# A change to a kernel

A Trainium2 kernel in raw Bass. Each change is traced through the code before it is run; then its result is given, and at the end why.

## The inputs

From the reference program:

~~~python
D_MODEL = 2048
BATCH = 1
SEQ = 256
DEPTH = 1
DEC_BATCH = 8
DEC_SEQ = 8
PAST_LEN = 256
PAGE_SIZE = 128
HEAD_DIM = 128
NSA_HEADS = 8
NSA_KV_HEADS = 2
NSA_GROUP = NSA_HEADS // NSA_KV_HEADS
CMP_LEN = 32
CMP_STRIDE = 16
SEL_BLOCK = 64
SEL_TOP_N = 16
WINDOW = 512
FORCE_BONUS = 1.0e4
MOBA_HEADS = 4
MOBA_BLOCK = 256
MOBA_TOP_K = 3
MEM_HEADS = 4
N_MEM = 256
NSA_Q_BLOCK = 64
MOBA_Q_BLOCK = 32
NSA_WIDTH = NSA_HEADS * HEAD_DIM
NSA_KV_WIDTH = NSA_KV_HEADS * HEAD_DIM
MOBA_WIDTH = MOBA_HEADS * HEAD_DIM
MEM_WIDTH = MEM_HEADS * HEAD_DIM
N_BRANCH = 3
IN_SPLITS = (NSA_WIDTH, 2 * NSA_KV_WIDTH, 2 * NSA_KV_WIDTH, 2 * NSA_KV_WIDTH, 3 * NSA_HEADS, NSA_WIDTH,
             MOBA_WIDTH, 2 * MOBA_WIDTH, MOBA_WIDTH, MEM_WIDTH, MEM_WIDTH, N_BRANCH * D_MODEL)
IN_WIDTH = sum(IN_SPLITS)
RMS_EPS = 1e-6
NEG_INF = -1e30
kernel_name = 'hybrid_nsa_moba_memory_step'
_drawn_inputs = setup_inputs
def setup_inputs(seed: int = 0) -> dict:
    key = jax.random.key(seed)
    ks = jax.random.split(key, 24)
    f32 = jnp.float32
    n_pages = PAST_LEN // PAGE_SIZE
    n_pool = (5 * DEC_BATCH * n_pages + 3) // 4
    win_rows = min(WINDOW, PAST_LEN)
    def nrm(k, shape, scale):
        return jax.random.normal(k, shape, f32) * scale
    page_table = jax.random.permutation(ks[0], n_pool)[:DEC_BATCH * n_pages].reshape(DEC_BATCH, n_pages).astype(jnp.int32)
    return {
        'x_prompt': nrm(ks[1], (BATCH, SEQ, D_MODEL), 1.0),
        'x_sample': nrm(ks[2], (DEC_BATCH, DEC_SEQ, D_MODEL), 1.0),
        'cache_cmp_kv': nrm(ks[3], (DEPTH, n_pool, PAGE_SIZE, 2, NSA_KV_HEADS, HEAD_DIM), 1.0),
        'cache_sel_kv': nrm(ks[4], (DEPTH, n_pool, PAGE_SIZE, 2, NSA_KV_HEADS, HEAD_DIM), 1.0),
        'cache_moba_kv': nrm(ks[5], (DEPTH, n_pool, PAGE_SIZE, 2, MOBA_HEADS, HEAD_DIM), 1.0),
        'cache_win_kv': nrm(ks[6], (DEPTH, DEC_BATCH, win_rows, 2, NSA_KV_HEADS, HEAD_DIM), 1.0),
        'cache_mem_kv': nrm(ks[7], (DEPTH, DEC_BATCH, N_MEM, 2, MEM_HEADS, HEAD_DIM), 1.0),
        'page_table': page_table,
        'mem_prompt': nrm(ks[8], (BATCH, N_MEM, D_MODEL), 1.0),
        'norm_g': 1.0 + nrm(ks[9], (DEPTH, D_MODEL), 0.1),
        'w_in': nrm(ks[10], (DEPTH, D_MODEL, IN_WIDTH), D_MODEL ** -0.5),
        'phi_pos': nrm(ks[11], (DEPTH, 2, CMP_LEN, HEAD_DIM), 0.1),
        'phi_w1': nrm(ks[12], (DEPTH, 2, CMP_LEN, HEAD_DIM, HEAD_DIM), (CMP_LEN * HEAD_DIM) ** -0.5),
        'phi_w2': nrm(ks[13], (DEPTH, 2, HEAD_DIM, HEAD_DIM), HEAD_DIM ** -0.5),
        'mem_norm_g': 1.0 + nrm(ks[14], (DEPTH, D_MODEL), 0.1),
        'w_mem_kv': nrm(ks[15], (DEPTH, D_MODEL, 2 * MEM_WIDTH), D_MODEL ** -0.5),
        'w_br_nsa': nrm(ks[16], (DEPTH, NSA_WIDTH, D_MODEL), NSA_WIDTH ** -0.5),
        'w_br_moba': nrm(ks[17], (DEPTH, MOBA_WIDTH, D_MODEL), MOBA_WIDTH ** -0.5),
        'w_br_mem': nrm(ks[18], (DEPTH, MEM_WIDTH, D_MODEL), MEM_WIDTH ** -0.5),
        'w_out': nrm(ks[19], (DEPTH, D_MODEL, D_MODEL), D_MODEL ** -0.5),
        'final_norm_g': 1.0 + nrm(ks[20], (D_MODEL,), 0.1),
    }
def setup_inputs(seed=0):
    import zlib
    import numpy as np
    out = dict(_drawn_inputs(seed))
    spreads = {}
    factors = {'phi_pos': 5.805}
    for name, (base, spread) in spreads.items():
        noise = np.random.default_rng([zlib.crc32(name.encode()), seed]).standard_normal(out[name].shape)
        drawn = base * np.exp(spread * noise) if base else spread * noise
        out[name] = jnp.asarray(drawn.astype(out[name].dtype))
    for name, factor in factors.items():
        out[name] = (out[name] * factor).astype(out[name].dtype)
    return out
~~~

## The kernel

This version passes the check below. Parts that the changes do not touch are left out, as marked.

~~~python
import numpy as np
import concourse.bass as bass
from concourse import mybir
from contextlib import ExitStack
P = 128
D_MODEL, SEQ, DEC_BATCH, DEC_SEQ, PAST, PAGE = 2048, 256, 8, 8, 256, 128
HD, NSA_H, GROUPS, MOBA_H, MEM_H, N_MEM = 128, 8, 2, 4, 4, 256
REP = NSA_H // GROUPS
CMP_LEN, CMP_STRIDE = 32, 16
N_CMP = SEQ // CMP_STRIDE - 1
EPS = 1e-6
NEG = -1e30
KB = D_MODEL // P
N_SMP = DEC_BATCH * DEC_SEQ
TOK = SEQ + N_SMP
HEADS = NSA_H + MOBA_H + MEM_H
PAGES = PAST // PAGE
KEYS_S = PAST + DEC_SEQ
SEQS = DEC_BATCH + 1
SCALE = HD ** -0.5
W_CMP, W_SEL, W_WIN, W_GN = 1024, 1536, 2048, 2560
W_ZN, W_QB, W_KB, W_ZB, W_QM, W_ZM, W_GM = 2584, 3608, 4120, 5144, 5656, 6168, 6680
NG = 3 * NSA_H
J_K, J_MEM, J_CMP, J_Q, J_PHI, J_V, J_Z, J_G0, J_MRG, J_OUT, J_END = 0, 4, 8, 10, 16, 20, 24, 32, 40, 64, 72
NGP = 32
FIRST_SEQS = 5
HALF = TOK // 2
OUT_PARTS = ((0, 0, 2), (0, 2, 6), (0, 6, 8), (0, 8, 12), (0, 12, 16), (1, 0, 4), (1, 4, 8), (1, 8, 12), (1, 12, 14), (1, 14, 16))
HEAD = ((0, 1), (1, 2), (2, 4), (4, 7), (7, 10), (10, 13), (13, 16))
# ... lines 30 to 32 left out
ALU = mybir.AluOpType
ACT = mybir.ActivationFunctionType
AX = mybir.AxisListType.X
class Chain:
    def __init__(self, eng, sem):
        self.eng, self.sem, self.n, self.reg, self.per, self.at = eng, sem, 0, None, 0, 0
    def loop(self, reg, per):
        self.reg, self.per, self.at = reg, per, 0
    def end(self, trips):
        assert self.at == self.per, ("chain", self.at, self.per)
        self.n += self.per * trips
        self.reg, self.at = None, 0
    def add(self, ins):
        self.at += 1
        ins.then_inc(self.sem, 1)
        return self.n + self.at if self.reg is None else self.reg * self.per + (self.n + self.at)
    def wait(self, mark):
        self.eng.wait_ge(self.sem, mark)
    def link(self, ins):
        self.wait(self.add(ins))
    def settle(self):
        self.n, self.at = self.n + self.at, 0
def build(nc, A):
    ctx = ExitStack()
    with ctx:
        def sem(name):
            return ctx.enter_context(nc.semaphore(name))
        BASE = 16512
        LIMIT = 229344
        ctx.enter_context(nc.sbuf_tensor("arena", [P, (LIMIT - BASE) // 4 - 64], f32))
        top = [BASE]
        def at(name, shape, dt, offset):
            size = 4 * int(np.prod(shape[1:]))
            assert offset % 32 == 0 and offset + size <= LIMIT - 64, (name, offset, size)
            return nc.alloc_sbuf_tensor_at(name, shape, dt, offset=offset)
        def fixed(name, shape, dt=f32):
            t = at(name, shape, dt, top[0])
            top[0] += -(-4 * int(np.prod(shape[1:])) // 32) * 32
            return t
        raw = fixed("raw", [P, 2, KB, P])
        w_hi = fixed("w_hi", [P, 2, KB, P], f32r)
        w_lo = fixed("w_lo", [P, 2, KB, P], f32r)
        h_hi = fixed("h_hi", [P, KB, TOK], f32r)
        h_lo = fixed("h_lo", [P, KB, TOK], f32r)
# ... lines 77 to 99 left out
        F = top[0]
        Z_, O_, Q_, K_, V_, G_ = F, F + 20480, F + 40960, F + 61440, F + 81920, F + 94208
        x_t = at("x_t", [P, KB, TOK], f32, Z_)
# ... lines 103 to 179 left out
        y_last = fixed("y_last", [P, 4, HALF])
        y_sum = fixed("y_sum", [P, 2, HALF])
        y_diag = fixed("y_diag", [P, 2, P])
        bank = [ctx.enter_context(nc.psum_tensor(f"bank{n}", [P, 512], f32)) for n in range(8)]
        W, (S0, S1, S2, P0, P1, OB) = bank[:2], bank[2:]
        gate_dram = nc.dram_tensor("gate_scratch", [N_SMP, NG], f32, kind="Internal").ap()
        vnew_dram = nc.dram_tensor("vnew_scratch", [N_SMP, 8 * P], f32, kind="Internal").ap()
        def two(name):
            return [sem(f"{name}{u}") for u in range(2)]
        raw_ready, hi_ready, lo_ready, mm_done, w_free = [two(n) for n in ("raw_ready", "hi_ready", "lo_ready", "mm_done", "w_free")]
        v_out, g12_rdy = two("v_out"), two("g12_rdy")
        m_in, next_in = [[sem(f"{name}{n}") for n in range(4)] for name in ("m_in", "next_in")]
        x_in, first_in, second_in = [[sem(f"{name}{n}") for n in range(len(HEAD))] for name in ("x_in", "first_in", "second_in")]
        v_raw_in = [sem(f"v_raw_in{n}") for n in range(4)]
        v_hi_rdy, v_lo_rdy = sem("v_hi_rdy"), sem("v_lo_rdy")
        (gains_in, ones_rdy, first_gd, second_hi, second_lo, next_hi, next_lo, x_squared, m_squared, x_summed, m_summed, ss_done, rms_v, rms_r, hi_x, lo_x, hi_m, lo_m, gn_in, gn_rdy, gn_done, gn_copied,
         consts_in, g_turned, g_tanh, g_rows, pages_in, cmp_in, cmp_in2, c_hi_rdy, c_lo_rdy, c_half, mem_back, pos_in, own_cmp, hid_x, hid_e, hid_rdy, kc_done,
         kc_rdy, im_v, im_r, im_rdy, v_turned, v_rows_rdy, kv_out, gate_wr, gate_rd, vnew_wr, win_wr) = [sem(n) for n in (
             "gains_in ones_rdy first_gd second_hi second_lo next_hi next_lo x_squared m_squared x_summed m_summed ss_done rms_v rms_r hi_x lo_x hi_m lo_m gn_in gn_rdy gn_done gn_copied "
             "consts_in g_turned g_tanh g_rows pages_in cmp_in cmp_in2 c_hi_rdy c_lo_rdy c_half mem_back pos_in own_cmp hid_x hid_e hid_rdy kc_done "
             "kc_rdy im_v im_r im_rdy v_turned v_rows_rdy kv_out gate_wr gate_rd vnew_wr win_wr").split()]
        (s_ready, vc_rdy, max_rdy, exp_done, p_ready, pt_ready, pt_copied, o_ready, o_copied, z_rdy, z_tanh, z_done, g0_rdy,
         smp_saved, pt_win_copied) = [sem(n) for n in ("s_ready vc_rdy max_rdy exp_done p_ready pt_ready pt_copied o_ready "
                                        "o_copied z_rdy z_tanh z_done g0_rdy smp_saved pt_win_copied").split()]
        (b_staged, kt_in, vs_in, bs_ready, bvc_rdy, bmax_rdy, bexp_done, bp_ready, bpt_ready, bpt_copied, brow_ready,
         brow_copied, bo_ready, bo_copied, pad_zero, new_zero, pc_zero, pb_zero, bias_in) = [
            sem(n) for n in ("b_staged kt_in vs_in bs_ready bvc_rdy bmax_rdy bexp_done bp_ready bpt_ready bpt_copied "
                             "brow_ready brow_copied bo_ready bo_copied pad_zero new_zero pc_zero pb_zero bias_in").split()]
        (oz_rdy, oz_hi_rdy, oz_lo_rdy, mrg_rdy, mrg_hi_rdy, mrg_lo_rdy, y_in, y_sums, y_half, y_put, y_pres, y_squared, y_ssd, y_v, y_r, y_turned, y_inv, y_gained, y_rdy, y_wr) = [
            sem(n) for n in ("oz_rdy oz_hi_rdy oz_lo_rdy mrg_rdy mrg_hi_rdy mrg_lo_rdy y_in y_sums y_half y_put y_pres y_squared y_ssd y_v y_r "
                             "y_turned y_inv y_gained y_rdy y_wr").split()]
        dve_chain = sem("dve_chain")
        carrier = sem("carrier")
        block = ctx.enter_context(nc.Block())
        def one(t, idx, n=TOK, first=0):
            return t[:, bass.ds(idx, 1), first:first + n].rearrange("p a c -> p (a c)")
        def positions(half):
            return slice(0, CMP_STRIDE) if half is None else slice(half * CMP_STRIDE // 2, (half + 1) * CMP_STRIDE // 2)
        def raw_blocks(c, q0, q1, half):
            return cmp_t[:, c, q0:q1, :].rearrange("p q (g s n) -> p (q g) s n", g=PAGES, s=CMP_STRIDE)[:, :, positions(half), :]
        def low_blocks(c, q0, q1, half):
            return c_lo[:, c, q0:q1, :].rearrange("p q (g s n) -> p (q g) s n", g=PAGES, s=CMP_STRIDE)[:, :, positions(half), :]
        def high_blocks(q0, q1, half):
            return c_hi[:, positions(half), q0 * CMP_STRIDE:q1 * CMP_STRIDE].rearrange("p s (q n) -> p q s n", n=PAGE // CMP_STRIDE)
        def cross_rows(i, q):
            flat = p_x[:].rearrange("p q n -> p (q n)")
            if i >= MOBA_H:
                return p_x[:, q, :]
            return flat[:, P:3 * P] if q else flat[:, 0:P]
        @block.sync
        def _(sp):
            def weight_tile(u, j):
                sp.wait_ge(lo_ready[u], j + 1)
                sp.dma_start(raw[:, u, :, :].rearrange("p k c -> p (k c)"),
                             A["stream"][bass.ds(j * 2 + u, 1), :, :].rearrange("a p c -> p (a c)")
                             ).then_inc(raw_ready[u], 16)
            def weight_tiles(j0, j1):
                with sp.Fori(j0, j1) as j:
                    for u in range(2):
                        weight_tile(u, j)
            def memory_rows(n):
                sp.dma_start(m_t[:, 4 * n:4 * n + 4, :], A["m_t"][:, 4 * n:4 * n + 4, :]).then_inc(m_in[n], 16)
            def page_of(b, n):
                return sp.value_load(pages[0:1, b * PAGES + n:b * PAGES + n + 1], min_val=0, max_val=A["n_pool"] - 1)
            def compression_page(b, n):
                page = page_of(b, n)
                for c in range(2):
                    sp.dma_start(cmp_t[:, c, 2 * b:2 * b + 2, n * PAGE:(n + 1) * PAGE],
                                 A["cmp_pages"][bass.ds(page, 1), c, :, :, :].rearrange("a p g r -> p (a g) r")).then_inc(cmp_in if b < FIRST_SEQS else cmp_in2, 16)
            for u in range(2):
                sp.sem_inc(raw_ready[u], 16)
            for n, (k0, k1) in enumerate(HEAD):
                sp.dma_start(raw_a[:, k0:k1, :].rearrange("p k c -> p (k c)"), A["stream"][0, :, k0 * P:k1 * P]).then_inc(first_in[n], 16)
                sp.dma_start(raw[:, 1, k0:k1, :].rearrange("p k c -> p (k c)"), A["stream"][1, :, k0 * P:k1 * P]).then_inc(second_in[n], 16)
            for n in range(4):
                sp.dma_start(raw[:, 0, 4 * n:4 * n + 4, :].rearrange("p k c -> p (k c)"),
# ... lines 256 to 266 left out
            for u in range(2):
                sp.wait_ge(mm_done[u], J_MEM + 5)
            sp.wait_ge(pages_in, 16)
            for b in range(DEC_BATCH):
# ... lines 271 to 282 left out
            def load_keys(b):
                for n in range(PAGES):
                    page = page_of(b, n)
                    sp.dma_start(kt_nsa[:, 0:2, n * PAGE:(n + 1) * PAGE],
                                 A["sel_k"][bass.ds(page, 1)].rearrange("a p g r -> p (a g) r")).then_inc(kt_in, 16)
                    sp.dma_start(kt_moba[:, :, n * PAGE:(n + 1) * PAGE],
                                 A["moba_k"][bass.ds(page, 1)].rearrange("a p g r -> p (a g) r")).then_inc(kt_in, 16)
                sp.dma_start(kt_nsa[:, 2:4, 0:PAST], A["win_k"][b]).then_inc(kt_in, 16)
                sp.dma_start(kt_mem[:], A["mem_k"][b]).then_inc(kt_in, 16)
            def load_values(b):
                for n in range(PAGES):
                    page = page_of(b, n)
                    sp.dma_start(vs_sel[:, n, :], A["sel_v"][bass.ds(page, 1)].rearrange("a p c -> p (a c)")).then_inc(vs_in, 16)
                    sp.dma_start(vs_moba[:, n, :], A["moba_v"][bass.ds(page, 1)].rearrange("a p c -> p (a c)")).then_inc(vs_in, 16)
                sp.dma_start(vs_win[:], A["win_v"][b].rearrange("n p c -> p n c")).then_inc(vs_in, 16)
                sp.dma_start(vs_mem[:], A["mem_v"][b].rearrange("n p c -> p n c")).then_inc(vs_in, 16)
                sp.dma_start(vs_new[0:DEC_SEQ, :], vnew_dram[b * DEC_SEQ:(b + 1) * DEC_SEQ, :]).then_inc(vs_in, 16)
# ... lines 300 to 331 left out
        def _(pool):
# ... lines 333 to 336 left out
            pool.dma_start(fold[:], A["fold"]).then_inc(gn_in, 16)
            pool.wait_ge(mm_done[1], 4)
            pool.dma_start(pages[:], A["page_table"]).then_inc(pages_in, 16)
            for dst, name in ((w_phi2, "phi_w2"), (dist, "dist"), (mask_cmp, "mask_cmp"),
# ... lines 341 to 355 left out
            for u in range(2):
                pool.wait_ge(mm_done[u], J_MEM + 5)
            pool.dma_start(cmp_t[:, :, 2 * SEQS, :], A["phi_pos"]).then_inc(pos_in, 16)
            for u in range(2):
# ... lines 360 to 389 left out
            for n in range(DEC_BATCH):
                pool.wait_ge(mm_done[1], J_MRG + 2 * n + 2)
                pool.dma_start(A["win_old"][n], A["cache_win"][n]).then_inc(win_wr, 16)
            for u in range(2):
                pool.wait_ge(mm_done[u], J_OUT + 1)
            pool.dma_start(y_t[:], A["x_t"]).then_inc(y_in, 16)
            pool.wait_ge(mrg_rdy, KB)
            nc.gpsimd.memset(y_ss[:], 0.0).then_inc(y_sums, 1)
# ... lines 398 to 408 left out
        def _(act):
            def split_hi(u, j):
                act.wait_ge(raw_ready[u], j * 16 + 16)
                act.wait_ge(mm_done[u], j + 1)
                nc.scalar.activation(w_hi[:, u], raw[:, u], ACT.Copy).then_inc(hi_ready[u], 1)
            act.sem_inc(v_rows_rdy, 2)
            act.dma_start(gains[:], A["gains"]).then_inc(gains_in, 16)
            def tokens(n):
                k0, k1 = HEAD[n]
                act.dma_start(x_t[:, k0:k1, :], A["x_t"][:, k0:k1, :]).then_inc(x_in[n], 16)
            for n in range(4):
                tokens(n)
            def high_part(hi, x, gain, k0, k1, done):
                for kb in range(k0, k1):
                    nc.scalar.activation(hi[:, kb, :], x[:, kb, :], ACT.Identity, scale=gains[:, gain, kb:kb + 1]).then_inc(done, 1)
            def square(sq, x, n, done):
                nc.scalar.activation(sq[:, 4 * n:4 * n + 4], x[:, 4 * n:4 * n + 4], ACT.Square).then_inc(done, 1)
            act.wait_ge(ones_rdy, 1)
            nc.scalar.activation(st[:, 15:16], ones[:, 0:1], ACT.Identity)
            act.wait_ge(gains_in, 16)
            def second_high(n):
                k0, k1 = HEAD[n]
                act.wait_ge(second_in[n], 16)
                nc.scalar.activation(w_hi[:, 1, k0:k1], raw[:, 1, k0:k1], ACT.Copy).then_inc(second_hi, 1)
            def next_high(n):
                act.wait_ge(next_in[n], 16)
                nc.scalar.activation(w_hi[:, 0, 4 * n:4 * n + 4], raw[:, 0, 4 * n:4 * n + 4], ACT.Copy).then_inc(next_hi, 1)
            for n, (k0, k1) in enumerate(HEAD):
                second_high(n)
                act.wait_ge(x_in[n], 16)
                high_part(h_hi, x_t, 0, k0, k1, hi_x)
                if 0 < n < 4:
                    tokens(n + 3)
            act.sem_inc(hi_ready[1], 1)
            for n in range(4):
                next_high(n)
            act.sem_inc(hi_ready[0], 1)
            square(x_sq, x_t, 0, x_squared)
            square(x_sq, x_t, 1, x_squared)
            split_hi(1, 1)
            square(x_sq, x_t, 2, x_squared)
            square(x_sq, x_t, 3, x_squared)
            split_hi(0, 2)
            act.wait_ge(lo_x, KB)
            act.wait_ge(gn_done, 1)
            act.wait_ge(x_squared, 4)
            for n in range(2):
                act.wait_ge(m_in[n], 16)
                square(m_sq, m_t, n, m_squared)
            split_hi(1, 2)
            act.wait_ge(rms_v, 1)
            nc.scalar.activation(inv[:], rt[:, 0, :], ACT.Sqrt).then_inc(rms_r, 1)
            for n in range(2, 4):
                act.wait_ge(m_in[n], 16)
                square(m_sq, m_t, n, m_squared)
            act.wait_ge(x_summed, 5)
            high_part(m_hi, m_t, 1, 0, 4, hi_m)
            split_hi(0, 3)
            high_part(m_hi, m_t, 1, 4, 16, hi_m)
            split_hi(1, 3)
            for u in range(2):
                split_hi(u, J_MEM)
            act.wait_ge(rms_v, 2)
            nc.scalar.activation(inv_m[:], rt[:, 0, 0:N_MEM], ACT.Sqrt).then_inc(rms_r, 1)
            act.wait_ge(im_v, 1)
            nc.scalar.activation(st[:, 10:12], st[:, 8:10], ACT.Sqrt).then_inc(im_r, 1)
# ... lines 475 to 477 left out
            def turned_v(u, n, idx, m, new):
                act.wait_ge(v_turned, n - 3)
                tb = (P0, P1)[u]
                nc.scalar.activation(v_new[64:P, bass.ds(new, 1), :].rearrange("p a c -> p (a c)"),
                                     tb[64:P, 256:384], ACT.Copy)
                nc.scalar.activation(v_rows[:, :, bass.ds(idx * P, P)],
                                     tb[:, 0:256].rearrange("p (n d) -> p n d", n=2), ACT.Copy).then_inc(v_rows_rdy, 1)
                act.dma_start(A["kv_out"][bass.ds(m + 12, 1)].rearrange("a p c -> p (a c)"), v_tmp[:, u, :]).then_inc(v_out[u], 16)
            with act.Fori(0, 2) as k:
# ... lines 487 to 492 left out
            for n in range(2):
                act.wait_ge(mm_done[n], J_MEM + 5)
            for n in range(2):
                nc.scalar.activation(mem_rows[:, n, :], (S2, OB)[n][:], ACT.Copy, scale=st[:, 10 + n:11 + n]).then_inc(v_rows_rdy, 2)
            act.wait_ge(v_rows_rdy, 2 + 4)
            for n in range(2):
# ... lines 499 to 503 left out
            def cmp_high(c, q0, q1, half=None):
                src, dst = raw_blocks(c, q0, q1, half), high_blocks(q0, q1, half)
                nc.scalar.activation(dst, src, ACT.Copy).then_inc(c_hi_rdy, 1)
            act.wait_ge(cmp_in, 16 * PAGES * 2 * FIRST_SEQS)
            cmp_high(0, 0, 2 * FIRST_SEQS)
# ... lines 509 to 516 left out
            def hidden_tanh(c):
                act.wait_ge(hid_x, c + 1)
                nc.scalar.activation(he[:, c, 0:270], hx[:, c, 0:270], ACT.Tanh, scale=0.5).then_inc(hid_e, 1)
# ... lines 520 to 536 left out
            def value_pair(k):
                for u in range(2):
                    split_hi(u, k + (J_V + 1))
                for u in range(2):
                    turned_v(u, k * 2 + (4 + u), k * 2 + u, k * 2 + u, k * 2 + u)
            def softmax_rows(p, n, bias):
                nc.scalar.activation(p, p, ACT.Exp, bias=bias, accum_out=sums[:, n:n + 1]).then_inc(exp_done, 1)
# ... lines 544 to 558 left out
            def sample_exps(b):
                act.wait_ge(bmax_rdy, b * 3 + 1)
                nc.scalar.activation(pb_nsa[:, 0:KEYS_S], pb_nsa[:, 0:KEYS_S], ACT.Exp, bias=nmx[:, 0:1], accum_out=sums[:, 0:1]).then_inc(bexp_done, 1)
                nc.scalar.activation(pb_nsa[0:64, 288:288 + N_CMP], S0[0:64, 272:272 + N_CMP], ACT.Exp, bias=nmx[0:64, 1:2],
                                     accum_out=sums[0:64, 1:2]).then_inc(bexp_done, 1)
                act.wait_ge(bmax_rdy, b * 3 + 2)
                nc.scalar.activation(pb_moba[:, 0:KEYS_S], pb_moba[:, 0:KEYS_S], ACT.Exp, bias=nmx[:, 2:3], accum_out=sums[:, 2:3]).then_inc(bexp_done, 1)
                act.wait_ge(bmax_rdy, b * 3 + 3)
                nc.scalar.activation(pb_mem[:], S2[:, 0:N_MEM], ACT.Exp, bias=nmx[:, 3:4], accum_out=sums[:, 3:4]).then_inc(bexp_done, 1)
            def z_tanh_tile(u, i):
                split_hi(u, i + (J_Z + 1))
                act.wait_ge(z_rdy, i * 2 + u + 1)
                if i + u:
                    act.wait_ge(z_done, i * 2 + u)
                nc.scalar.activation(z_tmp[:], z_t[:, i * 2 + u, :], ACT.Tanh, scale=0.5).then_inc(z_tanh, 1)
# ... lines 574 to 589 left out
            def gate0_tile(u, b):
                split_hi(u, b + (J_G0 + 1))
                act.wait_ge(w_free[u], b + (J_G0 + 2))
                nc.scalar.activation(g0_t[:, b * 2 + u, :], g0_t[:, b * 2 + u, :], ACT.Tanh, scale=0.5).then_inc(g0_rdy, 1)
            for b in range(DEC_BATCH):
# ... lines 595 to 597 left out
                act.wait_ge(bo_ready, b + 1)
                nc.scalar.activation(o_win[:], OB[:, 64:P], ACT.Copy).then_inc(bo_copied, 1)
                nc.scalar.activation(o_t[:, NSA_H:HEADS, SEQ + b * DEC_SEQ:SEQ + (b + 1) * DEC_SEQ],
                                     OB[:, P:3 * P].rearrange("p (h t) -> p h t", t=32)[:, :, 0:DEC_SEQ], ACT.Copy).then_inc(bo_copied, 1)
                gate0_tile(1, b)
            def oz_high(h0, h1):
                for h in range(h0, h1):
                    act.wait_ge(oz_rdy, h + 1)
                    nc.scalar.activation(oz_hi[:, h, :], oz[:, h % 2, :], ACT.Copy).then_inc(oz_hi_rdy, 1)
            oz_high(0, 4)
            for k in range(KB // 2):
# ... lines 609 to 615 left out
                for u in range(2):
                    split_hi(u, k * 3 + (J_MRG + 3))
                    act.wait_ge(mrg_rdy, k * 2 + u + 1)
                    nc.scalar.activation(mrg_hi[:, k * 2 + u, :], bt[:, 0, :], ACT.Copy).then_inc(mrg_hi_rdy, 1)
            def gained_block(kb):
                act.wait_ge(w_free[kb % 2], kb // 2 + (J_OUT + 2))
                nc.scalar.activation(y_out[:, :, kb, :], y_t[:, kb, :].rearrange("p (h c) -> p h c", h=2), ACT.Copy,
                                     scale=gains[:, 2, kb:kb + 1]).then_inc(y_gained, 1)
            def gained_half(u, h):
                kb = KB - 2 + u
                act.wait_ge(y_put, 2 * h + u + 1)
                nc.scalar.activation(y_out[:, h, kb, :], y_t[:, kb, h * HALF:(h + 1) * HALF], ACT.Copy, scale=gains[:, 2, kb:kb + 1]).then_inc(y_gained, 1)
            def squared_half(h):
                act.wait_ge(y_put, 2 * h + 1)
                nc.scalar.activation(y_last[:, 2 * h, :], y_t[:, KB - 2, h * HALF:(h + 1) * HALF], ACT.Square).then_inc(y_squared, 1)
# ... lines 631 to 645 left out
        def _(dve):
            ch = Chain(dve, dve_chain)
            def split_lo(u, j):
                dve.wait_ge(hi_ready[u], j + 1)
                nc.vector.tensor_tensor(w_lo[:, u], raw[:, u], w_hi[:, u].bitcast(f32), ALU.subtract).then_inc(lo_ready[u], 1)
            for u in range(2):
                dve.sem_inc(lo_ready[u], 1)
# ... lines 653 to 655 left out
            dve.sem_inc(mrg_lo_rdy, 1)
            nc.vector.memset(ones[:], 1.0).then_inc(ones_rdy, 1)
            def root_input(n, total, v_sem):
                nc.vector.tensor_scalar(rt[:, 0, 0:n], total, 1.0 / D_MODEL, EPS, ALU.mult, ALU.add).then_inc(v_sem, 1)
            def inverse_root(n, out, r_sem, count):
                v, t, y = rt[:, 0, 0:n], rt[:, 1, 0:n], out[:, 0:n]
                dve.wait_ge(r_sem, count)
                ch.link(nc.vector.reciprocal(y, y))
                ch.link(nc.vector.tensor_tensor(t, y, y, ALU.mult))
                ch.link(nc.vector.tensor_tensor(t, t, v, ALU.mult))
                ch.link(nc.vector.tensor_scalar(t, t, -0.5, 1.5, ALU.mult, ALU.add))
                ch.link(nc.vector.tensor_tensor(y, y, t, ALU.mult))
            def low_part(lo, x, hi, gain, k0, k1, ready, done):
                for kb in range(k0, k1):
                    dve.wait_ge(ready, kb + 1)
                    nc.vector.scalar_tensor_tensor(lo[:, kb, :], x[:, kb, :], gains[:, gain, kb:kb + 1], hi[:, kb, :].bitcast(f32),
                                                   ALU.mult, ALU.subtract).then_inc(done, 1)
            def key_tile(n, bk, j):
                dve.wait_ge(mm_done[n % 2], j + 2)
                nc.vector.tensor_tensor(kv_t[:, 4 + n, :], bk[:, 0:TOK], inv[:], ALU.mult).then_inc(w_free[n % 2], 1)
            def gained(w, kbs, width):
                g = gains[:, 0, kbs].unsqueeze(2).to_broadcast([P, kbs.stop - kbs.start, width])
                return nc.vector.tensor_tensor(w, w, g, ALU.mult)
            def second_low(n):
                k0, k1 = HEAD[n]
                dve.wait_ge(second_hi, n + 1)
                nc.vector.tensor_tensor(w_lo[:, 1, k0:k1], raw[:, 1, k0:k1], w_hi[:, 1, k0:k1].bitcast(f32), ALU.subtract).then_inc(second_lo, 1)
            def next_low(n):
                dve.wait_ge(next_hi, n + 1)
                nc.vector.tensor_tensor(w_lo[:, 0, 4 * n:4 * n + 4], raw[:, 0, 4 * n:4 * n + 4], w_hi[:, 0, 4 * n:4 * n + 4].bitcast(f32),
                                        ALU.subtract).then_inc(next_lo, 1)
            def add_quarter(sq, n, squared, summed):
                dve.wait_ge(squared, n + 1)
                nc.vector.tensor_tensor(sq[:, 0:4], sq[:, 0:4], sq[:, 4 * n:4 * n + 4], ALU.add).then_inc(summed, 1)
                dve.wait_ge(summed, n)
            def add_last(sq, total, summed):
                nc.vector.tensor_tensor(sq[:, 0:2], sq[:, 0:2], sq[:, 2:4], ALU.add).then_inc(summed, 1)
                dve.wait_ge(summed, 4)
                nc.vector.tensor_tensor(total, sq[:, 0, :], sq[:, 1, :], ALU.add).then_inc(summed, 1)
            dve.wait_ge(gains_in, 16)
            def first_gained(n):
                kbs = slice(*HEAD[n])
                dve.wait_ge(first_in[n], 16)
                gained(raw_a[:, kbs], kbs, P).then_inc(first_gd, 1)
            first_gained(0)
            for n, (k0, k1) in enumerate(HEAD):
                if n + 1 < len(HEAD):
                    first_gained(n + 1)
                second_low(n)
                low_part(h_lo, x_t, h_hi, 0, k0, k1, hi_x, lo_x)
            dve.wait_ge(gn_in, 32)
            gained(w_gn[:], slice(0, KB), NGP).then_inc(gn_rdy, 1)
            dve.wait_ge(second_lo, len(HEAD))
            dve.sem_inc(lo_ready[1], 1)
            for n in range(4):
                next_low(n)
            dve.wait_ge(next_lo, 4)
            dve.sem_inc(lo_ready[0], 1)
            add_quarter(x_sq, 1, x_squared, x_summed)
            split_lo(1, 1)
            add_quarter(x_sq, 2, x_squared, x_summed)
            split_lo(0, 2)
            add_quarter(x_sq, 3, x_squared, x_summed)
            add_last(x_sq, x_ss[:], x_summed)
            dve.wait_ge(ss_done, 1)
            root_input(TOK, P1[:, 0:TOK], rms_v)
            split_lo(1, 2)
            inverse_root(TOK, inv, rms_r, 1)
            key_banks = (W[0], W[1], S0, S1, S2, OB, W[0], W[1])
            for n in range(4):
                key_tile(n, key_banks[n], n // 2)
            dve.wait_ge(gn_done, 1)
            nc.vector.tensor_tensor(v_tmp[:, 0, :], P0[:, 0:TOK], inv[:], ALU.mult).then_inc(gn_copied, 1)
            split_lo(0, 3)
            key_tile(4, key_banks[4], 2)
            dve.wait_ge(m_squared, 4)
            low_part(m_lo, m_t, m_hi, 1, 0, 8, hi_m, lo_m)
            split_lo(1, 3)
# ... lines 734 to 741 left out
            key_tile(7, W[1], 3)
            dve.wait_ge(ss_done, 2)
            root_input(N_MEM, P1[:, 0:N_MEM], rms_v)
            nc.vector.tensor_scalar(st[:, 8:10], P1[:, N_MEM:N_MEM + 2], 1.0 / D_MODEL, EPS, ALU.mult, ALU.add).then_inc(im_v, 1)
# ... lines 746 to 760 left out
            for k in range(2):
                for u in range(2):
                    dve.wait_ge(mm_done[u], J_MEM + 2 + k)
                    nc.vector.tensor_tensor(kv_t[:, 12 + 2 * k + u, 0:N_MEM], ((S0, S1), W)[k][u][:, 0:N_MEM], inv_m[:], ALU.mult).then_inc(w_free[u], 1)
                    split_lo(u, J_MEM + 1 + k)
            def value_tile(u, j, m, n, scale):
                dve.wait_ge(mm_done[u], j + 2)
                dve.wait_ge(v_out[u], m * 16 + 16)
                nc.vector.tensor_tensor(v_tmp[:, u, 0:n], W[u][:, 0:n], scale[:, 0:n], ALU.mult).then_inc(w_free[u], 1)
                split_lo(u, j + 1)
# ... lines 771 to 774 left out
            for k in range(2):
                for u in range(2):
                    dve.wait_ge(mm_done[u], J_CMP + k + 2)
                    ch.link(nc.vector.tensor_tensor(kv_t[:, 2 * k + u, :], W[u][:, 0:TOK], inv[:], ALU.mult))
                    dve.sem_inc(w_free[u], 1)
# ... lines 780 to 784 left out
            def query_tile(u, j, slot):
                dve.wait_ge(mm_done[u], j + 2)
                nc.vector.scalar_tensor_tensor(slot, W[u][:, 0:TOK], SCALE, inv[:], ALU.mult, ALU.mult).then_inc(w_free[u], 1)
                split_lo(u, j + 1)
            def cmp_low(c, q0, q1, count, half=None):
                src, high, dst = raw_blocks(c, q0, q1, half), high_blocks(q0, q1, half), low_blocks(c, q0, q1, half)
                dve.wait_ge(c_hi_rdy, count)
                nc.vector.tensor_tensor(dst, src, high.bitcast(f32), ALU.subtract).then_inc(c_lo_rdy, 1)
            with dve.Fori(0, J_PHI - J_Q - 2) as k:
                for u in range(2):
# ... lines 795 to 801 left out
            def hidden_in(c):
                first, second = ((S0, P0), (S1, P1))[c]
                rows = hx[:, c, 0:270].rearrange("p (q n) -> p q n", n=N_CMP)
                ch.link(nc.vector.tensor_copy(st[:, c:c + 1], first[:, 288:289]))
                ch.link(nc.vector.tensor_scalar_add(rows, first[:, 0:288].rearrange("p (q n) -> p q n", n=CMP_STRIDE)[:, :, 0:N_CMP], st[:, c:c + 1]))
                ch.link(nc.vector.tensor_copy(st[:, c:c + 1], second[:, 289:290]))
                nc.vector.scalar_tensor_tensor(rows, second[:, 0:288].rearrange("p (q n) -> p q n", n=CMP_STRIDE)[:, :, 1:CMP_STRIDE],
                                               st[:, c:c + 1], rows, ALU.add, ALU.add).then_inc(hid_x, 1)
            def hidden_out(c):
                dve.wait_ge(hid_e, c + 1)
                ch.link(nc.vector.tensor_scalar(he[:, c, 0:270], he[:, c, 0:270], 0.5, 0.5, ALU.mult, ALU.add))
                nc.vector.tensor_tensor(hid[:, c, :], hx[:, c, 0:270], he[:, c, 0:270], ALU.mult).then_inc(hid_rdy, 1)
# ... lines 814 to 870 left out
                def scale_p(p, n, q, br):
                    return nc.vector.tensor_scalar(p, p, rsc[:, n:n + 1], gate_rows[:, q, i * 3 + br:i * 3 + br + 1],
                                                   ALU.mult, ALU.mult)
# ... lines 874 to 922 left out
            def z_scaled(u, i):
                dve.wait_ge(mm_done[u], i + (J_Z + 2))
                ch.link(nc.vector.tensor_tensor(z_t[:, i * 2 + u, :], W[u][:, 0:TOK], inv[:], ALU.mult))
                dve.sem_inc(w_free[u], 1)
                dve.sem_inc(z_rdy, 1)
                split_lo(u, i + (J_Z + 1))
            def z_gated(u, i):
                slot = z_t[:, i * 2 + u, :]
                dve.wait_ge(z_tanh, i * 2 + (u + 1))
                nc.vector.scalar_tensor_tensor(slot, z_tmp[:], 1.0, slot, ALU.add, ALU.mult).then_inc(z_done, 1)
# ... lines 933 to 951 left out
            def gate0_scaled(u, b):
                dve.wait_ge(mm_done[u], b + (J_G0 + 2))
                nc.vector.tensor_tensor(g0_t[:, b * 2 + u, :], W[u][:, 0:TOK], inv[:], ALU.mult).then_inc(w_free[u], 1)
# ... lines 955 to 975 left out
            def oz_split(h0, h1):
                for h in range(h0, h1, 2):
                    for u in range(2):
                        if h:
                            dve.wait_ge(oz_lo_rdy, h + u - 1)
                        nc.vector.scalar_tensor_tensor(oz[:, u, :], o_t[:, h + u, :], 0.5, z_t[:, h + u, :], ALU.mult,
                                                       ALU.mult).then_inc(oz_rdy, 1)
                    for u in range(2):
                        dve.wait_ge(oz_hi_rdy, h + u + 1)
                        nc.vector.tensor_tensor(oz_lo[:, h + u, :], oz[:, u, :], oz_hi[:, h + u, :].bitcast(f32),
                                                ALU.subtract).then_inc(oz_lo_rdy, 1)
# ... lines 987 to 1014 left out
            def out_block(u, k):
                dve.wait_ge(mm_done[u], k + (J_OUT + 2))
                nc.vector.scalar_tensor_tensor(one(y_t, k * 2 + u), W[u][:, 0:TOK], 0.5, one(y_t, k * 2 + u), ALU.mult,
                                               ALU.add).then_inc(w_free[u], 1)
# ... lines 1019 to 1027 left out
            def half_added(u, h):
                slot = y_t[:, KB - 2 + u, h * HALF:(h + 1) * HALF]
                bk = ((P0, P1), (S2, OB))[h][u]
                ch.link(nc.vector.scalar_tensor_tensor(slot, bk[:, 0:HALF], 0.5, slot, ALU.mult, ALU.add))
                return nc.vector.scalar_tensor_tensor(slot, bk[:, HALF:TOK], 0.5, slot, ALU.mult, ALU.add)
            def low_added(u):
                slot = y_t[:, KB - 2 + u, :]
                return nc.vector.scalar_tensor_tensor(slot, W[u][:, 0:TOK], 0.5, slot, ALU.mult, ALU.add)
            def rest_summed(h):
                dve.wait_ge(y_sums, 2 * KB - 3)
                dve.wait_ge(y_squared, h + 1)
                return nc.vector.tensor_tensor(y_sum[:, h, :], y_ss[:, h * HALF:(h + 1) * HALF], y_last[:, 2 * h, :], ALU.add)
            def last_square(h):
                slot = y_t[:, KB - 1, h * HALF:(h + 1) * HALF]
                dve.wait_ge(y_put, 2 * h + 2)
                return nc.vector.tensor_tensor(y_last[:, 2 * h + 1, :], slot, slot, ALU.mult)
            v, y, t = st[:, 0:2], st[:, 3:5], st[:, 6:8]
            def mean(h):
                dve.wait_ge(y_ssd, h + 1)
                nc.vector.tensor_scalar(v, S0[:, 256 * h:256 * h + 2], 1.0 / D_MODEL, EPS, ALU.mult, ALU.add).then_inc(y_v, 1)
            def newton(h):
                dve.wait_ge(y_r, h + 1)
                ch.link(nc.vector.reciprocal(y, y))
                ch.link(nc.vector.scalar_tensor_tensor(t, y, -0.5, y, ALU.mult, ALU.mult))
                ch.link(nc.vector.tensor_tensor(t, t, v, ALU.mult))
                ch.link(nc.vector.scalar_tensor_tensor(y, t, 1.5, y, ALU.add, ALU.mult))
                if h:
                    dve.wait_ge(y_inv, 1)
                for n in range(2):
                    nc.vector.tensor_scalar_mul(y_diag[:, n, :], ident[:], st[:, 3 + n:4 + n]).then_inc(y_turned, 1)
            def scaled(n):
                h, k0, k1 = OUT_PARTS[n]
                out = y_out[:, h, k0:k1, :]
                dve.wait_ge(y_gained, KB if h == 0 else KB + 2)
                dve.wait_ge(y_inv, h + 1)
                nc.vector.tensor_tensor(out, out, (S1, P0)[h][:, 0:HALF].unsqueeze(1).to_broadcast([P, k1 - k0, HALF]),
                                        ALU.mult).then_inc(y_rdy, 1)
# ... lines 1065 to 1093 left out
        def _(pe):
            for u in range(2):
                pe.sem_inc(mm_done[u], 1)
            def part(u, j, hi, lo, n, kbs, out=None, first=0, last=KB - 1, spare=False):
                if kbs[0] == 0:
                    pe.wait_ge(lo_ready[u], j + 2)
                    if not spare:
                        pe.wait_ge(w_free[u], j + 1)
                out = W[u] if out is None else out
                for kb in kbs:
                    nc.tensor.matmul(out[:, 0:n], w_hi[:, u, kb, :], hi[:, kb, :], start=(kb == first), stop=False)
                    nc.tensor.matmul(out[:, 0:n], w_hi[:, u, kb, :], lo[:, kb, :], start=False, stop=False)
                    mm = nc.tensor.matmul(out[:, 0:n], w_lo[:, u, kb, :], hi[:, kb, :], start=False, stop=(kb == last))
                if kbs[-1] == KB - 1:
                    mm.then_inc(mm_done[u], 1)
            ALL, PART_A, PART_B, PART_C = range(KB), range(0, 5), range(5, 10), range(10, KB)
            def turn_value(u, n, blocks):
                pe.wait_ge(v_rows_rdy, n + 1)
                for m, first in enumerate((0, P, TOK - P)[:blocks]):
                    mm = nc.tensor.transpose((P0, P1)[u][:, m * P:(m + 1) * P], v_tmp[:, u, first:first + P], ident[:])
                mm.then_inc(v_turned, 1)
            pe.wait_ge(ones_rdy, 1)
            for n in range(9):
                nc.tensor.matmul(P1[:, 0:P], ones[:], ones[:], start=True, stop=True)
            def second_tile(n):
                pe.wait_ge(second_lo, n + 1)
                for kb in range(*HEAD[n]):
                    pe.wait_ge(lo_x, kb + 1)
                    nc.tensor.matmul(W[1][:, 0:TOK], w_hi[:, 1, kb, :], h_hi[:, kb, :], start=(kb == 0), stop=False)
                    nc.tensor.matmul(W[1][:, 0:TOK], w_hi[:, 1, kb, :], h_lo[:, kb, :], start=False, stop=False)
                    mm = nc.tensor.matmul(W[1][:, 0:TOK], w_lo[:, 1, kb, :], h_hi[:, kb, :], start=False, stop=(kb == KB - 1))
                return mm
            for n, (k0, k1) in enumerate(HEAD):
                pe.wait_ge(x_in[n], 16)
                pe.wait_ge(first_gd, n + 1)
                for kb in range(k0, k1):
                    mm = nc.tensor.matmul(W[0][:, 0:TOK], raw_a[:, kb, :], x_t[:, kb, :], start=(kb == 0), stop=(kb == KB - 1))
                if n:
                    second_tile(n - 1)
            mm.then_inc(mm_done[0], 1)
            second_tile(len(HEAD) - 1).then_inc(mm_done[1], 1)
            pe.wait_ge(gn_rdy, 1)
            for m in range(4):
                for n in range(4):
                    mm = nc.tensor.matmul(P0[NGP * n:NGP * n + NGP, 0:TOK], w_gn[:, 4 * m + n, :], x_t[:, 4 * m + n, :],
                                          start=(m == 0), stop=(m == 3))
            mm.then_inc(gn_done, 1)
            for n in range(4):
                pe.wait_ge(next_lo, n + 1)
                for kb in range(4 * n, 4 * n + 4):
                    nc.tensor.matmul(S0[:, 0:TOK], w_hi[:, 0, kb, :], h_hi[:, kb, :], start=(kb == 0), stop=False)
                    nc.tensor.matmul(S0[:, 0:TOK], w_hi[:, 0, kb, :], h_lo[:, kb, :], start=False, stop=False)
                    mm = nc.tensor.matmul(S0[:, 0:TOK], w_lo[:, 0, kb, :], h_hi[:, kb, :], start=False, stop=(kb == KB - 1))
            mm.then_inc(mm_done[0], 1)
            part(1, 1, h_hi, h_lo, TOK, ALL, S1, spare=True)
            pe.wait_ge(x_summed, 5)
            nc.tensor.matmul(P1[:, 0:TOK], ones[:], x_ss[:], start=True, stop=True).then_inc(ss_done, 1)
            part(0, 2, h_hi, h_lo, TOK, ALL, S2, spare=True)
            part(1, 2, h_hi, h_lo, TOK, ALL, OB, spare=True)
            for u in range(2):
                pe.wait_ge(w_free[u], 2)
                part(u, 3, h_hi, h_lo, TOK, ALL, spare=True)
            pe.wait_ge(m_summed, 5)
            pe.wait_ge(rms_v, 1)
            for n in range(2):
                nc.tensor.matmul(P1[:, N_MEM + n:N_MEM + n + 1], m_ss[:, n * P:(n + 1) * P], ones[:, 0:1], start=True, stop=True)
            nc.tensor.matmul(P1[:, 0:N_MEM], ones[:], m_ss[:], start=True, stop=True).then_inc(ss_done, 1)
            pe.wait_ge(gn_copied, 1)
            for m, first in enumerate((0, P, TOK - P)):
                mm = nc.tensor.matmul(P0[:, m * P:m * P + NGP], v_tmp[:, 0, first:first + P], fold[:], start=True, stop=True)
            mm.then_inc(g_turned, 1)
            pe.wait_ge(lo_m, KB)
            for u in range(2):
                pe.wait_ge(w_free[u], 3)
# ... lines 1168 to 1175 left out
            for t in range(4):
                u, j = t % 2, J_MEM + 2 + t // 2
                pe.wait_ge(lo_ready[u], j + 2)
                for i in range(4):
                    kb = 4 * t + i
                    high, low = (w[:, u, 4 * i:4 * i + 4, :].rearrange("p k c -> p (k c)") for w in (w_hi, w_lo))
                    for n in range(2):
# ... lines 1183 to 1185 left out
                        mm = nc.tensor.matmul(out[:], m_hi[:, kb, rows], low, start=False, stop=(kb == KB - 1))
                mm.then_inc(mm_done[u], 1)
            for j in range(J_CMP, J_CMP + 2):
                for u in range(2):
# ... lines 1190 to 1196 left out
            for k in range(4):
# ... lines 1198 to 1201 left out
                for s in range(CMP_STRIDE):
# ... lines 1203 to 1206 left out
                    if k == 1 and s == 7:
                        mm.then_inc(c_half, 1)
                mm.then_inc(mm_done[1], 1)
            pe.wait_ge(hid_rdy, 1)
            nc.tensor.matmul(S2[:, 0:270], w_phi2[:, 0, :], hid[:, 0, :], start=True, stop=True).then_inc(kc_done, 1)
            def turn_pair(k):
                for u in range(2):
                    pe.wait_ge(w_free[u], k + (J_V + 2))
                    turn_value(u, k * 2 + (u + 4), 3)
            def first_value_pair():
                part(0, J_V, h_hi, h_lo, TOK, ALL)
                pe.wait_ge(w_free[1], J_V + 1)
                for kb in ALL:
                    if kb % 4 == 0:
                        pe.wait_ge(v_lo_rdy, kb // 4 + 1)
                    nc.tensor.matmul(W[1][:, 0:TOK], w_hi[:, 1, kb, :], h_hi[:, kb, :], start=(kb == 0), stop=False)
                    nc.tensor.matmul(W[1][:, 0:TOK], w_hi[:, 1, kb, :], h_lo[:, kb, :], start=False, stop=False)
                    mm = nc.tensor.matmul(W[1][:, 0:TOK], w_lo[:, 1, kb, :], h_hi[:, kb, :], start=False, stop=(kb == KB - 1))
                mm.then_inc(mm_done[1], 1)
            def value_pair(k):
                part(0, k + J_V, h_hi, h_lo, TOK, range(0, 3))
                turn_pair(k - 1)
                part(0, k + J_V, h_hi, h_lo, TOK, range(3, KB))
                part(1, k + J_V, h_hi, h_lo, TOK, ALL)
# ... lines 1231 to 1315 left out
            def sample_turn(b):
                for n, (bk, p) in enumerate(((P0, pb_nsa), (P1, pb_moba), (S2, pb_mem))):
                    pe.wait_ge(bp_ready, b * 3 + (n + 1))
                    for m in range(3 if n < 2 else 2):
                        mm = nc.tensor.transpose(bk[:, m * P:(m + 1) * P], p[:, m * P:(m + 1) * P], ident[:])
                    mm.then_inc(bpt_ready, 1)
# ... lines 1322 to 1349 left out
            def sample_columns(b):
                pe.wait_ge(brow_copied, b + 1)
                for m in range(3):
                    mm = nc.tensor.transpose(OB[:, m * P:(m + 1) * P], o_rows[:, m, :], ident[:])
                mm.then_inc(bo_ready, 1)
# ... lines 1355 to 1413 left out
            def half_part(u, h, kbs):
                out = ((P0, P1), (S2, OB))[h][u][:, 0:TOK].rearrange("p (n c) -> p n c", n=2)
                for kb in kbs:
                    mm = nc.tensor.matmul(out, w_hi[:, u, kb, :], mrg_both[:, :, kb, h * HALF:(h + 1) * HALF], start=(kb == 0), stop=(kb == KB - 1))
                if kbs[-1] == KB - 1:
                    mm.then_inc(y_half, 1)
            def low_part(u):
                for kb in ALL:
                    mm = nc.tensor.matmul(W[u][:, 0:TOK], w_lo[:, u, kb, :], mrg_hi[:, kb, :], start=(kb == 0), stop=(kb == KB - 1))
                mm.then_inc(y_half, 1)
            firsts = (0, HALF - P)
            def factor_products(h):
                for n, (c0, c1) in enumerate(((0, P), (P, HALF))):
                    pe.wait_ge(y_turned, 2 * h + n + 1)
                    mm = nc.tensor.matmul((S1, P0)[h][:, c0:c1], ones[:], y_diag[:, n, P - (c1 - c0):P], start=True, stop=True)
                mm.then_inc(y_inv, 1)
# ... lines 1430 to 1453 left out
def kernel(**inputs):
# ... lines 1455 to 1458 left out
    def tiles(m, c0, n):
        return m[:, c0:c0 + n * P].reshape(KB, P, n, P).transpose(2, 1, 0, 3).reshape(n, P, KB * P)
# ... lines 1461 to 1474 left out
    def blocks_t(x):
        return x.reshape(-1, KB, P).transpose(2, 1, 0)
    def keys_t(x):
        return x.transpose(0, 3, 2, 1)
# ... lines 1479 to 1488 left out
    slopes = np.tile(np.concatenate([s_nsa, s_moba, np.zeros(4)]).astype(np.float32), (P, 1))
    t, s = np.arange(DEC_SEQ)[:, None] + PAST, np.arange(KEYS_S)[None, :]
    d_smp = np.where(s <= t, s - t, NEG)
    bias_nsa = np.tile((s_nsa[:, None, None] * d_smp).reshape(64, KEYS_S), (2, 1)).astype(np.float32)
# ... lines 1493 to 1501 left out
    host = {
        "w_gn": w_gn, "fold": np.tile(np.eye(NGP, dtype=np.float32), (P // NGP, 1)),
# ... lines 1504 to 1523 left out
    for name, v in host.items():
        arrays["in_" + name] = np.ascontiguousarray(v)
        A[name] = nc.dram_tensor("in_" + name, v.shape, mybir.dt.from_np(v.dtype), kind="ExternalInput").ap()
    for name, shape in out_shapes.items():
        A[name] = nc.dram_tensor("out_" + name, shape, f32, kind="ExternalOutput").ap()
# ... lines 1529 to 1533 left out
    def pick(ks, vs):
        both = np.stack([kv[:, ks], kv[:, vs]], 1)
        return both[:SEQ][None, None], both[SEQ:].reshape(1, DEC_BATCH, DEC_SEQ, 2, -1, HD)
# ... lines 1537 to 1546 left out
~~~

## The check

Each version is built for the chip and then run in the instruction-level simulator with its race detector on. The run must end, and the outputs must be finite and agree with the reference within bounds. A version can fail by a data race, a semaphore race, a deadlock, NaN or inf, wrong values, a read of memory that it has not written, or a refusal by the build. The simulator fills memory that was never written with NaN and refuses most reads of bytes that still belong to an earlier tile.

## Change 1, to the kernel above

~~~diff
--- before.py
+++ after.py
@@ -192,10 +192,10 @@
         x_in, first_in, second_in = [[sem(f"{name}{n}") for n in range(len(HEAD))] for name in ("x_in", "first_in", "second_in")]
         v_raw_in = [sem(f"v_raw_in{n}") for n in range(4)]
         v_hi_rdy, v_lo_rdy = sem("v_hi_rdy"), sem("v_lo_rdy")
-        (gains_in, ones_rdy, first_gd, second_hi, second_lo, next_hi, next_lo, x_squared, m_squared, x_summed, m_summed, ss_done, rms_v, rms_r, hi_x, lo_x, hi_m, lo_m, gn_in, gn_rdy, gn_done, gn_copied,
+        (gains_in, ones_rdy, first_gd, second_gd, next_hi, next_lo, x_squared, m_squared, x_summed, m_summed, ss_done, rms_v, rms_r, hi_x, lo_x, hi_m, lo_m, gn_in, gn_rdy, gn_done, gn_copied,
          consts_in, g_turned, g_tanh, g_rows, pages_in, cmp_in, cmp_in2, c_hi_rdy, c_lo_rdy, c_half, mem_back, pos_in, own_cmp, hid_x, hid_e, hid_rdy, kc_done,
          kc_rdy, im_v, im_r, im_rdy, v_turned, v_rows_rdy, kv_out, gate_wr, gate_rd, vnew_wr, win_wr) = [sem(n) for n in (
-             "gains_in ones_rdy first_gd second_hi second_lo next_hi next_lo x_squared m_squared x_summed m_summed ss_done rms_v rms_r hi_x lo_x hi_m lo_m gn_in gn_rdy gn_done gn_copied "
+             "gains_in ones_rdy first_gd second_gd next_hi next_lo x_squared m_squared x_summed m_summed ss_done rms_v rms_r hi_x lo_x hi_m lo_m gn_in gn_rdy gn_done gn_copied "
              "consts_in g_turned g_tanh g_rows pages_in cmp_in cmp_in2 c_hi_rdy c_lo_rdy c_half mem_back pos_in own_cmp hid_x hid_e hid_rdy kc_done "
              "kc_rdy im_v im_r im_rdy v_turned v_rows_rdy kv_out gate_wr gate_rd vnew_wr win_wr").split()]
         (s_ready, vc_rdy, max_rdy, exp_done, p_ready, pt_ready, pt_copied, o_ready, o_copied, z_rdy, z_tanh, z_done, g0_rdy,
@@ -426,15 +426,10 @@
             act.wait_ge(ones_rdy, 1)
             nc.scalar.activation(st[:, 15:16], ones[:, 0:1], ACT.Identity)
             act.wait_ge(gains_in, 16)
-            def second_high(n):
-                k0, k1 = HEAD[n]
-                act.wait_ge(second_in[n], 16)
-                nc.scalar.activation(w_hi[:, 1, k0:k1], raw[:, 1, k0:k1], ACT.Copy).then_inc(second_hi, 1)
             def next_high(n):
                 act.wait_ge(next_in[n], 16)
                 nc.scalar.activation(w_hi[:, 0, 4 * n:4 * n + 4], raw[:, 0, 4 * n:4 * n + 4], ACT.Copy).then_inc(next_hi, 1)
             for n, (k0, k1) in enumerate(HEAD):
-                second_high(n)
                 act.wait_ge(x_in[n], 16)
                 high_part(h_hi, x_t, 0, k0, k1, hi_x)
                 if 0 < n < 4:
@@ -676,10 +671,10 @@
             def gained(w, kbs, width):
                 g = gains[:, 0, kbs].unsqueeze(2).to_broadcast([P, kbs.stop - kbs.start, width])
                 return nc.vector.tensor_tensor(w, w, g, ALU.mult)
-            def second_low(n):
-                k0, k1 = HEAD[n]
-                dve.wait_ge(second_hi, n + 1)
-                nc.vector.tensor_tensor(w_lo[:, 1, k0:k1], raw[:, 1, k0:k1], w_hi[:, 1, k0:k1].bitcast(f32), ALU.subtract).then_inc(second_lo, 1)
+            def second_gained(n):
+                kbs = slice(*HEAD[n])
+                dve.wait_ge(second_in[n], 16)
+                gained(raw[:, 1, kbs], kbs, P).then_inc(second_gd, 1)
             def next_low(n):
                 dve.wait_ge(next_hi, n + 1)
                 nc.vector.tensor_tensor(w_lo[:, 0, 4 * n:4 * n + 4], raw[:, 0, 4 * n:4 * n + 4], w_hi[:, 0, 4 * n:4 * n + 4].bitcast(f32),
@@ -699,13 +694,13 @@
                 gained(raw_a[:, kbs], kbs, P).then_inc(first_gd, 1)
             first_gained(0)
             for n, (k0, k1) in enumerate(HEAD):
+                second_gained(n)
                 if n + 1 < len(HEAD):
                     first_gained(n + 1)
-                second_low(n)
                 low_part(h_lo, x_t, h_hi, 0, k0, k1, hi_x, lo_x)
             dve.wait_ge(gn_in, 32)
             gained(w_gn[:], slice(0, KB), NGP).then_inc(gn_rdy, 1)
-            dve.wait_ge(second_lo, len(HEAD))
+            dve.wait_ge(mm_done[1], 1)
             dve.sem_inc(lo_ready[1], 1)
             for n in range(4):
                 next_low(n)
@@ -1116,22 +1111,18 @@
             for n in range(9):
                 nc.tensor.matmul(P1[:, 0:P], ones[:], ones[:], start=True, stop=True)
             def second_tile(n):
-                pe.wait_ge(second_lo, n + 1)
+                pe.wait_ge(second_gd, n + 1)
                 for kb in range(*HEAD[n]):
-                    pe.wait_ge(lo_x, kb + 1)
-                    nc.tensor.matmul(W[1][:, 0:TOK], w_hi[:, 1, kb, :], h_hi[:, kb, :], start=(kb == 0), stop=False)
-                    nc.tensor.matmul(W[1][:, 0:TOK], w_hi[:, 1, kb, :], h_lo[:, kb, :], start=False, stop=False)
-                    mm = nc.tensor.matmul(W[1][:, 0:TOK], w_lo[:, 1, kb, :], h_hi[:, kb, :], start=False, stop=(kb == KB - 1))
+                    mm = nc.tensor.matmul(W[1][:, 0:TOK], raw[:, 1, kb, :], x_t[:, kb, :], start=(kb == 0), stop=(kb == KB - 1))
                 return mm
             for n, (k0, k1) in enumerate(HEAD):
                 pe.wait_ge(x_in[n], 16)
                 pe.wait_ge(first_gd, n + 1)
                 for kb in range(k0, k1):
                     mm = nc.tensor.matmul(W[0][:, 0:TOK], raw_a[:, kb, :], x_t[:, kb, :], start=(kb == 0), stop=(kb == KB - 1))
-                if n:
-                    second_tile(n - 1)
+                second = second_tile(n)
             mm.then_inc(mm_done[0], 1)
-            second_tile(len(HEAD) - 1).then_inc(mm_done[1], 1)
+            second.then_inc(mm_done[1], 1)
             pe.wait_ge(gn_rdy, 1)
             for m in range(4):
                 for n in range(4):
~~~

### Trace

1. The diff, in order.
 - Semaphore list: `second_hi`, `second_lo` go and `second_gd` arrives, in both the tuple and the string.
 - ACT: `second_high` and its call go; they wrote `w_hi[:, 1]` from `raw[:, 1]`.
 - DVE: `second_low` (wrote `w_lo[:, 1]`) becomes `second_gained`, which multiplies `raw[:, 1, kbs]` in place by the gain and increments `second_gd`.
 - DVE loop: `second_gained(n)` comes before `first_gained(n + 1)`.
 - DVE: `dve.wait_ge(second_lo, len(HEAD))` becomes `dve.wait_ge(mm_done[1], 1)`, ahead of `dve.sem_inc(lo_ready[1], 1)`.
 - PE: `second_tile` waits on `second_gd` and does one fp32 matmul per block, `raw[:, 1, kb, :]` by `x_t[:, kb, :]` into `W[1]`. It is called in the same trip as the first tile. The `lo_x` waits go.

2. Names. Each list loses two names and gains one, in the same position. No printed line still uses `second_hi` or `second_lo`. The unpacking matches.

3. Operands. `raw` is [P, 2, KB, P] with the default f32, and `x_t` is f32. The product is K=128, M=128, N=320 in fp32, the same form as the `raw_a` by `x_t` product. 320 fp32 columns take 1280 of the bank's 2048 bytes. `gained` with width P takes a [P, k, P] slice and a broadcast gain, and both SBUF inputs are on all 128 partitions from 0. Legal.

4. Arithmetic. The old tile summed w·(x·g) in split parts; the new one sums (w·g)·x. `key_tile(1, W[1], 0)` multiplies by `inv` afterwards, as it does for tile 0. For kb=0 `start` is true and for kb=15 `stop` is true. W[0] and W[1] are separate banks, so two open groups do not clear each other's bits. The values agree if the bytes stay intact.

5. Can the head deadlock? Trip 0: DVE waits `second_in[0]`, both queued by SP at the start, then `first_in[1]`, then `hi_x` 1 from ACT, which needs only `x_in[0]`, gains and `ones_rdy`. PE needs `first_gd` 1 and `second_gd` 1. Trip 3: ACT has issued `tokens(4)`, `tokens(5)` at n=1 and 2, and issues `tokens(6)` at n=3. Trip 6: `second_gd` reaches 7, and PE waits for 7. None of these DVE or ACT waits depends on PE beyond `ones_rdy`'s DVE side. No cycle.

6. The removed `lo_x` waits. Who now orders `h_hi` and `h_lo` before the S0 tile? PE waits `next_lo` n+1; `next_low` follows every `low_part` on DVE's queue, and each `low_part` waited `hi_x`. The Trainium skill's page on PSUM calls the VectorE queue strict FIFO and says that an increment attached to an engine instruction fires on its completion, so PE's wait on `next_lo` covers the earlier `low_part` instructions without a direct wait on the last `lo_x`. The order rests on that wait, not on how many DVE instructions stand between the last `low_part` and `next_lo`.

7. `w_hi[:, 1]` and `w_lo[:, 1]`. Their first writers are now `split_hi(1, 1)` and `split_lo(1, 1)`. ACT still does `act.sem_inc(hi_ready[1], 1)`, so `hi_ready[1]` is 1, then 2 after `split_hi(1, 1)`, and `split_lo(1, 1)` waits for 2. PE `part(1, 1, ...)` waits `lo_ready[1]` 3: initial 1, manual 2, split 3. The counts hold and no unwritten bytes are read.

8. What does `dve.wait_ge(mm_done[1], 1)` wait for? The PE stream opens with `for u in range(2): pe.sem_inc(mm_done[u], 1)`. So `mm_done[1]` is 1 before any matmul, and `second.then_inc(mm_done[1], 1)` raises it to 2. The convention elsewhere agrees: `split_hi(u, j)` waits `mm_done[u]` at j+1, so j=1 waits for 2 to know that tile 0 is finished, and `key_tile(1, W[1], 0)` waits for j+2 = 2. A threshold of 1 is met by the opening increment and says nothing about the second tile.

9. What does the following increment release? `lo_ready[1]` goes from 1 to 2. SP's `weight_tile(1, 1)` waits `lo_ready[1]` at j+1 = 2 and then loads `raw[:, 1, :, :]` whole from stream entry 3. It is in fact the guard for reuse of `raw[:, 1]`. Previously only ACT and DVE read that half, and `second_lo` at 7 covered both. Now PE reads it as the stationary operand until kb=15.

10. Does anything else hold DVE behind PE at that point? DVE's stream before it: `second_gained(6)`, `low_part` for kb 13 to 15 waiting on `hi_x` (ACT), `gn_in` 32, and `gained(w_gn...)`. `hi_x` depends on ACT and DMAs, and ACT waits on no matmul in this stretch. `gn_in` comes from DMAs; the printed `fold` DMA is one, and the lines before it are left out. None of the printed waits names a matmul of the second tile. PE after `second_gd` 7 must still run up to three first-tile and three second-tile blocks of 320 columns, and may be further behind.

11. Does ACT's `mm_done[1]` wait rescue it? `split_hi(1, 1)` waits for `mm_done[1]` 2, but it runs after the DMA has landed (`raw_ready[1]` at 32). It protects `w_hi`, not `raw`. SP's own wait in `weight_tile` is only `lo_ready[u]`. The SP lines between the first `next_in` DMAs and the `J_MEM + 5` wait are left out; the printed function that makes this load carries no wait on PE.

12. A second gap at the same spot: DVE no longer waits on any completion of its own `gained` over `raw[:, 1]` before the `sem_inc`. The Trainium skill's PSUM page warns that an increment on a sequencer instruction does not signal completion of earlier engine instructions. So even DVE's last in-place write is not directly closed before `lo_ready[1]` 2, though `gained(w_gn...)` lies between.

13. Is this a semaphore race? Both increments of `mm_done[1]` come from PE in order, and the wait has one definite meeting increment, the opening one. The semaphore is well defined but too early. The conflict is on memory: an SP DMA write of `raw[:, 1]` against PE reads in `second_tile`.

14. Weighing. Names, operands, banks, arithmetic and liveness hold. The fault is the threshold 1 where the second tile's completion is 2, which leaves SP's refill of `raw[:, 1]` unordered with the second tile's matmuls. Wrong values could follow if the DMA lands early, but a race detector meets the unordered pair first. One escape is an unseen SP wait on PE ahead of `weight_tile(1, 1)`. The forecast is a data race on `raw[:, 1]`.

Verdict before the run: it fails with a data race (chance of passing: 5 in 100).

### Result

The version failed with a data race.

~~~text
RaceCondition: Single-core race (core 0)
WRITE(raw_49) without proper synchronization with prior op READ(raw_49) which is PE instruction #11, but this WRITE is only synchronized with PE instructions through #0. The current op is SDMA packets on HWDGE queue of SP (qSPDynamicHW) engines 0,1,2,3,4,5,6,7,8,9,10,11,12,13,14,15 (#18 on engine 0).
Prior Instruction I-4460 :  PE Matmult wait:S[second_gd]>=1 out=[dt.float32@bank1_set:[[512, 128], [1, 320]]] in=[dt.float32@x_t_75_set:[[5120, 128], [1, 320]], dt.float32@raw_49_set+2048:[[4096, 128], [1, 128]]] start_tensor_calc=True stop_tensor_calc=False tile_size=(128, 128) tile_position=(0, 0) 
Current Instruction I-167 :  SP DMACopy wait:S[lo_ready1]>=2 out=[dt.float32@raw_49_set+2048:[[4096, 128], [1, 2048]]] in=[dt.float32@in_stream_set+786432:[[2048, 128], [1, 2048]]] queue=qSPDynamicHW mode=Copy oob_is_err=True cce_op=AluOpType.bypass single_packet=False ant_dge_precooked=True  update:S[raw_ready1]+=16
~~~

## Trying a fix

Steps 8 and 9 found this fault. PE #11 is the `second_tile` read of `raw[:, 1]`; SP's I-167, waiting for `lo_ready1` 2, is `weight_tile(1, 1)`. PE order through #0 reflects the opening `mm_done[1]` increment; the repair needs threshold 2.

~~~diff
--- before.py
+++ after.py
@@ -701,5 +701,5 @@
             dve.wait_ge(gn_in, 32)
             gained(w_gn[:], slice(0, KB), NGP).then_inc(gn_rdy, 1)
-            dve.wait_ge(mm_done[1], 1)
+            dve.wait_ge(mm_done[1], 2)
             dve.sem_inc(lo_ready[1], 1)
             for n in range(4):
~~~

Count 2 arrives only with the last second-tile matmul, so SP's refill follows every read and, through `second_gd`, every in-place gain. The matmuls need only loads and gains issued before this wait, so no cycle arises, and the third increment needs `lo_ready[1]` 3, which follows the wait. The removed `lo_x` waits add little risk: `next_lo` comes later on DVE and should carry that order. Left-out buffer overlaps weigh little. Chance of passing: 91 in 100.

The patched version passed the check.

The run confirms that threshold 2 orders the refill of `raw[:, 1]` after the second tile; the patched version was not run on a chip. The patch cures the fault and keeps the whole change. It gives up an overlap: DVE's `next_low` calls now stand behind the second tile. A wait on `mm_done[1]` at 2 in SP, ahead of the `weight_tile(1, 1)` load, would be another place; it was not tried, and the SP lines around that call are left out. The pass bears out the forecast on the removed `lo_x` waits.

## Why change 1 failed

The deciding rule comes from the code: a wait proves that an instruction has finished only at a count that cannot be reached without that instruction's own increment or one ordered after its completion. Before the change, `second_lo` at 7 covered both reading engines, ACT and DVE, and PE did not read `raw[:, 1]`. The Trainium skill's TensorE page says that matmuls complete in program order. A chip has no order in the failing version either: the DMA could overwrite weights still being read.

The trace in hindsight. The forecast was right. Step 8 decided it, with steps 9 and 10 carrying the early increment to the SP refill. Step 11 left open an unseen SP wait on PE; the message settles it, since the write had no order behind the second tile's read. Step 12's second gap is closed in the patched version: count 2 follows PE's wait for `second_gd` 7. Step 6's order without the `lo_x` waits is unchanged in the patched version, where the checker accepts it; the chip was not run.

To carry over. When a change makes a further engine read a buffer, find the wait that releases its refill and recount the threshold from the semaphore's opening increment, so that the wait cannot be met before the last read has finished.
